# A change to a kernel

A Trainium2 kernel in Tile for eight cores. Each change is traced through the code before it is run; then its result is given, and at the end why.

## The inputs

From the reference program:

~~~python
D_MODEL = 1024
BATCH = 1
SEQ = 2048
DEPTH = 2
N_A_LAYERS = DEPTH // 2
N_B_LAYERS = DEPTH - N_A_LAYERS
CHUNK = 128
A_EXPAND = 2
A_WIDTH = A_EXPAND * D_MODEL
A_GROUPS = 16
A_GROUP_DIM = A_WIDTH // A_GROUPS
HEAD_DIM = 64
N_Q_HEADS = D_MODEL // HEAD_DIM
N_KV_HEADS = max(1, N_Q_HEADS // 8)
Q_PER_KV = N_Q_HEADS // N_KV_HEADS
B_WIDTH = N_Q_HEADS * HEAD_DIM
KV_WIDTH = N_KV_HEADS * HEAD_DIM
WINDOW = 128
ROPE_THETA = 10000.0
EPS = 1e-5
kernel_name = "yoco_gmlp_swa_sink_hybrid"
_drawn_inputs = setup_float32
def setup_float32(seed: int = 0) -> dict:
    key = jax.random.key(0)
    ks = jax.random.split(key, 20)
    f32 = jnp.float32
    nrm = lambda k, shp, sc: jax.random.normal(k, shp, f32) * sc
    return {
        "x": nrm(ks[0], (BATCH, SEQ, D_MODEL), 1.0),
        "a_norm_g": 1.0 + nrm(ks[1], (N_A_LAYERS, D_MODEL), 0.02),
        "a_w_in": nrm(ks[2], (N_A_LAYERS, D_MODEL, 3 * A_WIDTH), D_MODEL ** -0.5),
        "a_ln_g": 1.0 + nrm(ks[3], (N_A_LAYERS, A_WIDTH), 0.02),
        "a_ln_b": nrm(ks[4], (N_A_LAYERS, A_WIDTH), 0.02),
        "a_ws": nrm(ks[5], (N_A_LAYERS, A_GROUPS, CHUNK, CHUNK), 0.5 * CHUNK ** -0.5),
        "a_bs": 1.0 + nrm(ks[6], (N_A_LAYERS, A_GROUPS, CHUNK), 0.02),
        "a_w_out": nrm(ks[7], (N_A_LAYERS, A_WIDTH, D_MODEL), 0.5 * A_WIDTH ** -0.5),
        "kv_norm_g": 1.0 + nrm(ks[8], (D_MODEL,), 0.02),
        "w_kv": nrm(ks[9], (D_MODEL, 2 * KV_WIDTH), D_MODEL ** -0.5),
        "b_kv": nrm(ks[10], (2 * KV_WIDTH,), 0.02),
        "b_norm_g": 1.0 + nrm(ks[11], (N_B_LAYERS, D_MODEL), 0.02),
        "b_w_in": nrm(ks[12], (N_B_LAYERS, D_MODEL, 2 * B_WIDTH), D_MODEL ** -0.5),
        "b_bq": nrm(ks[13], (N_B_LAYERS, B_WIDTH), 0.02),
        "b_sinks": nrm(ks[14], (N_B_LAYERS, N_Q_HEADS), 1.0),
        "b_w_out": nrm(ks[15], (N_B_LAYERS, B_WIDTH, D_MODEL), B_WIDTH ** -0.5),
        "final_norm_g": 1.0 + nrm(ks[16], (D_MODEL,), 0.02),
    }
def setup_float32(seed=0):
    import zlib
    import numpy as np
    out = dict(_drawn_inputs(seed))
    spreads = {}
    factors = {'a_norm_g': 5.861,
     'a_ln_g': 8.0,
     'a_ln_b': 8.0,
     'a_bs': 8.0,
     'kv_norm_g': 8.0,
     'b_kv': 4.956,
     'b_norm_g': 8.0,
     'b_bq': 8.0,
     'b_sinks': 64.0,
     'final_norm_g': 8.179}
    for name, (base, spread) in spreads.items():
        noise = np.random.default_rng([zlib.crc32(name.encode()), seed]).standard_normal(out[name].shape)
        drawn = base * np.exp(spread * noise) if base else spread * noise
        out[name] = __import__('jax').numpy.asarray(drawn.astype(out[name].dtype))
    for name, factor in factors.items():
        out[name] = (out[name] * factor).astype(out[name].dtype)
    return out
def setup_inputs():
    return {k: jnp.asarray(v).astype(jnp.bfloat16) for k, v in setup_float32(0).items()}
~~~

## The kernel

This version passes the check below. Lines that stand in the diff are not repeated here, as marked.

~~~python
import ml_dtypes
import numpy as np
from concourse import bass, mybir
from concourse.libnrt import PhysicalAddress, get_dma_mask_from_physical, logical_to_physical_core_id
BF = mybir.dt.bfloat16
F32 = mybir.dt.float32
ALU = mybir.AluOpType
ACT = mybir.ActivationFunctionType
AX = mybir.AxisListType
EPS = 1e-5
NEG = -1.0e30
def input_shard_spec():
    return {"x": (None, ("core_a", "core_b", "hbm"), None)}
def _tables():
    pos = np.arange(2048, dtype=np.float32)
    inv = (np.float32(10000.0) ** (-np.arange(0, 64, 2, dtype=np.float32) / np.float32(64))).astype(np.float32)
    ang = (pos[:, None] * inv[None, :]).astype(np.float32)
    cos, sin = np.cos(ang), np.sin(ang)
    t = np.concatenate([cos, cos, -sin, sin], axis=1).astype(np.float32)
    t = t.reshape(8, 2, 128, 128).transpose(0, 2, 1, 3).reshape(8, 128, 256)
    neg = np.zeros((8, 128, 1), np.float32)
    neg[0] = NEG / 64
    return np.ascontiguousarray(np.concatenate([t, neg], axis=2))
def _masks():
    p, f = np.arange(128)[:, None], np.arange(128)[None, :]
    mc, mp, ml = (f >= p), (f < p), (f <= p)
    m = np.concatenate([np.tile(mc, (1, 4)), np.tile(mp, (1, 4)), ml], axis=1)
    return np.ascontiguousarray(m.astype(ml_dtypes.bfloat16))
def kernel(tc, ins, outs):
    with tc.manual_schedule(engines={mybir.EngineType.PE, mybir.EngineType.Activation, mybir.EngineType.DVE}):
        _kernel(tc, ins, outs)
def _kernel(tc, ins, outs):
    nc = tc.nc
    out = outs[0]
    table = nc.inline_tensor(_tables(), name="rope_table")
    eye_t = nc.inline_tensor(np.eye(128, dtype=ml_dtypes.bfloat16), name="eye_table")
    mask_t = nc.inline_tensor(_masks(), name="mask_table")
    with tc.tile_pool(name="const", bufs=1) as cp, tc.tile_pool(name="work", bufs=2) as wk, \
            tc.tile_pool(name="wts", bufs=13) as wp, \
            tc.tile_pool(name="ps", bufs=1, space=bass.MemoryType.PSUM) as pp:
        def bank(i, shape, dt=F32):
            return pp.tile(shape, dt, tag=f"b{i}", name=f"ps{i}")
# ... lines 43 to 52 stand in the diff
            nc.sync.dma_start(t[:], view[:, k0:k0 + 4, n0:n0 + 512])
            return t
        def wload_rows(view, f0):
            t = wp.tile([128, 2, 1024], BF, tag="w", name="wr")
            nc.sync.dma_start(t[:], view[:, f0:f0 + 2, :])
            return t
        Wv = []
        for nb in range(4):
            Wv.append([wload(wv, k0, 2048 + nb * 512) for k0 in (0, 4)])
            if nb == 1:
                ws = cp.tile([128, 16, 128], BF, name="ws", tag="T4a")
                nc.sync.dma_start(ws[:], ins["a_ws"][0].rearrange("g t s -> t g s"))
                bs_b = cp.tile([128, 2048], BF, name="bs_b", tag="T4c")
                nc.sync.dma_start(bs_b[:], ins["a_bs"][0].flatten().partition_broadcast(128))
        Wu, Wg = [], []
        for nb in range(4):
            Wg.append([wload(wv, k0, 4096 + nb * 512) for k0 in (0, 4)])
            Wu.append([wload(wv, k0, nb * 512) for k0 in (0, 4)])
        wov = ins["a_w_out"][0].rearrange("(k p) n -> p k n", p=128)
        Wo = [wload_rows(wov, f) for f in range(0, 16, 2)]
        wkv = cp.tile([128, 8, 256], BF, name="wkv")
        nc.sync.dma_start(wkv[:], ins["w_kv"][:].rearrange("(k p) n -> p k n", p=128))
        fg = cp.tile([128, 1024], BF, name="fg")
        nc.sync.dma_start(fg[:], ins["final_norm_g"][:].partition_broadcast(128))
        wbv = ins["b_w_in"][0].rearrange("(k p) n -> p k n", p=128)
        Wbq = [[wload(wbv, k0, nb * 512) for k0 in (0, 4)] for nb in range(2)]
        Wbg = [[wload(wbv, k0, 1024 + nb * 512) for k0 in (0, 4)] for nb in range(2)]
# ... lines 80 to 86 stand in the diff
        gl = cp.tile([48, 128], BF, name="gl")
        nc.gpsimd.dma_start(gl[16:32, :], ins["a_ln_g"][0].rearrange("(k p) -> k p", p=128))
# ... lines 89 to 94 stand in the diff
        nc.gpsimd.dma_start(bkvr[:], ins["b_kv"][:].rearrange("(o n) -> o n", o=1))
        sk = cp.tile([128, 16], BF, name="sk")
        nc.gpsimd.dma_start(sk[:], ins["b_sinks"][0].partition_broadcast(128))
# ... lines 98 to 111 stand in the diff
            nc.vector.tensor_scalar(t[:], src, scale, EPS, ALU.mult, ALU.add)
            nc.gpsimd.tensor_tensor(dst, t[:], mhalf[:], ALU.pow)
        ga_ps = bank(6, [128, 8], BF)
        nc.tensor.transpose(ga_ps[:], gla[:], ident[0:8, 0:8])
        ag = cp.tile([128, 8], F32, name="ag")
        nc.vector.tensor_copy(ag[:], ga_ps[:])
        ident_f = cp.tile([128, 128], F32, name="ident_f")
        xT = cp.tile([128, 8, 256], BF, name="xT", tag="T4d")
        rx = cp.tile([128, 2], F32, name="rx")
        ssx = [wk.tile([128, 1], F32, tag="ss", name="ss") for c in range(2)]
        for c in range(2):
            junk = wk.tile([128, 1024], BF, tag="junk", name="junk", bufs=1)
            nc.scalar.activation(junk[:], x[:, c, :], ACT.Square, accum_out=ssx[c][:])
            for hh in range(2):
                tp = bank(c * 2 + hh, [128, 4, 128], BF)
                for k in range(4):
                    kk = hh * 4 + k
                    nc.tensor.transpose(tp[:, k, :], x[:, c, kk * 128:(kk + 1) * 128], ident[:])
                nc.vector.tensor_tensor(xT[:, hh * 4:hh * 4 + 4, c * 128:(c + 1) * 128], tp[:], ag[:, hh * 4:hh * 4 + 4].unsqueeze(2).to_broadcast([128, 4, 128]), ALU.mult)
        vraw_ = cp.tile([128, 2, 2048], F32, name="vraw", tag="T16")
        vraw = [vraw_[:, c, :] for c in range(2)]
        vst = [cp.tile([128, 4, 6], F32, name=f"vst{c}") for c in range(2)]
        vh_ = cp.tile([128, 2, 2048], BF, name="vh", tag="T8b")
        vh = [vh_[:, c, :] for c in range(2)]
        wsT = cp.tile([128, 16, 128], BF, name="wsT", tag="T4b")
        Cc = cp.tile([128, 16, 128], F32, name="Cc", tag="T8a")
        rx2 = cp.tile([128, 2], F32, name="rx2")
        rb = cp.tile([128, 256], F32, name="rb")
# ... lines 140 to 151 stand in the diff
        nc.vector.tensor_copy(ident_f[:], ident[:])
        nc.vector.tensor_tensor(rx2[:], rx[:], rx[:], ALU.mult)
        dgs = []
        for c in range(2):
            dg = wk.tile([128, 128], F32, tag="dg", name="dg")
            nc.vector.tensor_scalar(dg[:], ident_f[:], rx[:, c:c + 1], None, ALU.mult)
            dgs.append(dg)
        vblock(1)
        rb_ps = bank(7, [128, 256])
        for c in range(2):
            nc.tensor.matmul(rb_ps[:, c * 128:(c + 1) * 128], ones_f[:], dgs[c][:], start=True, stop=True)
        nc.scalar.copy(rb[:], rb_ps[:])
        gt_ps = bank(6, [128, 48], BF)
        nc.tensor.transpose(gt_ps[:], gl[:], ident[0:48, 0:48])
        nc.vector.tensor_copy(gt[:], gt_ps[:])
        lng, lnb = gt[:, 16:32], gt[:, 32:48]
        nc.vector.tensor_scalar(gt32[:], gt[:, 0:16], 32.0, None, ALU.mult)
        bg, kvg = gt32[:, 0:8], gt32[:, 8:16]
        for h in range(2):
            tp = bank(4 + h, [128, 8, 128], BF)
            for g in range(8):
# ... lines 173 to 203 stand in the diff
                ps_u, ps_g = bank(i % 2, [128, 256]), bank(2 + i % 2, [128, 256])
                for k in range(8):
                    nc.tensor.matmul(ps_g[:], Wg[nb][k // 4][:, k % 4, co:co + 128], xT[:, k, :], start=(k == 0), stop=(k == 7))
                for k in range(8):
                    nc.tensor.matmul(ps_u[:], Wu[nb][k // 4][:, k % 4, co:co + 128], xT[:, k, :], start=(k == 0), stop=(k == 7))
                gs = wk.tile([128, 256], F32, tag="gs", name="gs")
# ... lines 210 to 221 stand in the diff
                nc.vector.scalar_tensor_tensor(s2[:], ps_s[:].rearrange("p (c t) -> p c t", c=2), lng[:, m:m + 1], Cc[:, m, :].unsqueeze(1).to_broadcast([128, 2, 128]), ALU.mult, ALU.add)
                s3 = wk.tile([128, 256], F32, tag="s3", name="s3", bufs=2)
                nc.gpsimd.tensor_tensor(s3[:], uss[m][:], rb[:], ALU.mult)
# ... lines 225 to 236 stand in the diff
        nc.gpsimd.tensor_scalar(fg32[:], fg[:], 32.0, None, ALU.mult)
        hres = [cp.tile([128, 1024], F32, name=f"hres{c}") for c in range(2)]
        hsp = cp.tile([128, 4, 1024], BF, name="hsp", tag="T8b")
        hhi, hlo = [hsp[:, c, :] for c in range(2)], [hsp[:, 2 + c, :] for c in range(2)]
# ... lines 241 to 253 stand in the diff
        def wa_mm(c, pss, f0, f1):
# ... lines 255 to 268 stand in the diff
                    kk = (q * 4 + k) * 128
# ... lines 270 to 278 stand in the diff
            p3 = ps.rearrange("p (h d) -> p h d", d=64)
            b3 = dst_b.rearrange("p (h d) -> p h d", d=64)
            nc.vector.tensor_tensor(dst_a.rearrange("p (h d) -> p h d", d=64), p3, cosb, ALU.mult)
            for hf in range(2):
                s_ = tab[:, c * 128 + 64 + hf * 32:c * 128 + 96 + hf * 32].unsqueeze(1).to_broadcast([128, n, 32])
                nc.vector.tensor_tensor(b3[:, :, hf * 32:hf * 32 + 32], p3[:, :, (1 - hf) * 32:(2 - hf) * 32], s_, ALU.mult)
        krs = {}
        def kv_mm(c):
            ps = bank(2, [128, 256])
            for k in range(8):
# ... lines 289 to 294 stand in the diff
            kr = wk.tile([128, 2, 2, 64], BF, tag="kr", name="kr")
            for d in range(2):
                nc.vector.tensor_tensor(kr[:, :, d, :], ra[:].rearrange("p (h d) -> p h d", d=64), rb_[:].rearrange("p (h d) -> p h d", d=64), ALU.add)
            krs[c] = kr
        def k_tr(c):
            tp = bank(3, [128, 2, 128], BF)
            for h in range(2):
                nc.tensor.transpose(tp[:, h, :], krs[c][:, h, :, :].rearrange("p a b -> p (a b)"), ident[:])
            nc.scalar.copy(kvb[1 + c][:, 0:256], tp[:].rearrange("p a b -> p (a b)"))
        sg_ = cp.tile([128, 2, 1024], F32, name="sg", tag="T8a")
        sg = [sg_[:, c] for c in range(2)]
        def gate(c, n):
            ps = bank(6 + n, [128, 512])
            for k in range(8):
                nc.tensor.matmul(ps[:], hTb[c][:, k, :], Wbg[n][k // 4][:, k % 4, :], start=(k == 0), stop=(k == 7))
            nc.scalar.activation(sg[c][:, n * 512:(n + 1) * 512], ps[:], ACT.Silu)
        qT_ = cp.tile([128, 4, 4, 128], BF, name="qT", tag="T4c")
        qT = [[qT_[:, 2 * c + n] for n in range(2)] for c in range(2)]
        qrs = {}
        def q_mm(c, n):
            ps = bank(6 + n, [128, 512])
# ... lines 316 to 321 stand in the diff
            qr = wk.tile([128, 512], BF, tag="qr", name="qr")
            nc.gpsimd.tensor_tensor(qr[:], a[:], b[:], ALU.add)
            qrs[c, n] = qr
        def q_tr(c, n, bk):
            tp = bank(bk, [128, 4, 128], BF)
            for j in range(4):
                nc.tensor.transpose(tp[:, j, :], qrs[c, n][:, j * 128:(j + 1) * 128], ident[:])
            nc.scalar.copy(qT[c][n][:], tp[:])
        yy = cp.tile([128, 4, 1024], BF, name="yy", tag="T8c")
        yB = [yy[:, c] for c in range(2)]
        units = [(c, n, hf) for c in (1, 0) for n in range(2) for hf in range(2)]
        st = {}
        def hs(t, n, hf):
            return t[:, n * 512:(n + 1) * 512].rearrange("p (j h d) -> p h j d", h=2, d=64)[:, hf, :, :]
        def scores(u):
            c, n, hf = units[u]
            prev, cur = kvb[c], kvb[c + 1]
            rows = slice(hf * 64, hf * 64 + 64)
            b0 = u % 2 * 2
            pps, cps = bank(b0, [128, 4, 128]), bank(b0 + 1, [128, 4, 128])
            for j in range(4):
                if c == 0:
                    nc.tensor.matmul(pps[:, j, :], ones[rows, 0:128], negr[rows, 0:128], start=True, stop=False)
# ... lines 345 to 360 stand in the diff
            P = wk.tile([128, 4, 128], BF, tag="P", name="P")
            dn = wk.tile([128, 4], F32, tag="dn", name="dn")
# ... lines 363 to 369 stand in the diff
            tp = bank(4, [128, 4, 128], BF)
            for j in range(4):
# ... lines 372 to 387 stand in the diff
            vp = kvb[c][:, 256 + n * 64:256 + n * 64 + 64]
            vc = kvb[c + 1][:, 256 + n * 64:256 + n * 64 + 64]
            o = bank(5, [128, 4, 64])
# ... lines 391 to 417 stand in the diff
                for arm in tc.SwitchCoreId([mybir.EngineType.Pool], n=512):
                    rank = arm.logical % 8
                    nxt = logical_to_physical_core_id(arm.logical - rank + (rank + 1) % 8, arm.node_id_4)
                    pa = PhysicalAddress.from_phys(nxt, node_id=arm.node_id_4)
                    mask = get_dma_mask_from_physical(arm.pa.phys, nxt)
                    cc.remote_dma(kvb[0][:], kvb[2][:], remote_sem=cc.sems[0], pid=pa.pnc, routing_id=pa.rid, dma_engine_mask=mask)
                    prv = logical_to_physical_core_id(arm.logical - rank + (rank + 7) % 8, arm.node_id_4)
                    cc.wait_inc(cc.sems[0], bin(get_dma_mask_from_physical(prv, arm.pa.phys)).count("1"), acquire=[kvb[0][:]])
            def store(c, parts):
                for arm in tc.SwitchCoreId([mybir.EngineType.Pool, mybir.EngineType.SP], n=512):
                    rank = arm.logical % 8
                    dstc = logical_to_physical_core_id(arm.logical - rank, arm.node_id_4)
                    if rank == 0:
                        nc.sync.dma_start(out[0, c * 128:(c + 1) * 128, :], fo[c][:])
                        tot = 0
                        for r in range(1, 8):
                            sp = logical_to_physical_core_id(arm.logical + r, arm.node_id_4)
                            tot += bin(get_dma_mask_from_physical(sp, dstc)).count("1")
                        dv = out[0].rearrange("(r c p) n -> c p r n", r=8, c=2)[c]
                        for s, n0, n1 in parts:
                            cc.wait_inc(cc.sems[s], tot, acquire=[gath[c][:, :, n0:n1]])
                            nc.sync.dma_start(dv[:, 1:8, n0:n1], gath[c][:, 1:8, n0:n1])
                    else:
                        pa = PhysicalAddress.from_phys(dstc, node_id=arm.node_id_4)
                        mask = get_dma_mask_from_physical(arm.pa.phys, dstc)
                        for s, n0, n1 in parts:
                            cc.remote_dma(gath[c][:, rank, n0:n1], fo[c][:, n0:n1], remote_sem=cc.sems[s], pid=pa.pnc, routing_id=pa.rid, dma_engine_mask=mask)
            def ps2(b0):
# ... lines 446 to 513 stand in the diff
~~~

## The check

Each version is built for the chip and then run in the instruction-level simulator with its race detector on. The run must end, and the outputs must be finite and agree with the reference within bounds. A version can fail by a data race, a semaphore race, a deadlock, NaN or inf, wrong values, a read of memory that it has not written, or a refusal by the build. The simulator fills memory that was never written with NaN and refuses most reads of bytes that still belong to an earlier tile. Tile gives a tile its slot at its first write; tiles of one tag take their slots in the order in which the code first writes them, while other ready work may be reordered; a deadlock over slots is found when the kernel is built.

## Change 1, to the kernel above

~~~diff
--- before.py
+++ after.py
@@ -43,10 +43,10 @@
         ident = cp.tile([128, 128], BF, name="ident")
         nc.scalar.dma_start(ident[:], eye_t[:, :])
         gla = cp.tile([8, 128], BF, name="gla")
-        nc.scalar.dma_start(gla[:], ins["a_norm_g"][0].rearrange("(k p) -> k p", p=128))
         x = cp.tile([128, 2, 1024], BF, name="x")
-        for c in range(2):
-            nc.sync.dma_start(x[:, c, :], ins["x"][0, c * 128:(c + 1) * 128, :])
+        nc.sync.dma_start(x[:, 0, :], ins["x"][0, 0:128, :])
+        nc.sync.dma_start(gla[:], ins["a_norm_g"][0].rearrange("(k p) -> k p", p=128))
+        nc.sync.dma_start(x[:, 1, :], ins["x"][0, 128:256, :])
         wv = ins["a_w_in"][0].rearrange("(k p) n -> p k n", p=128)
         def wload(view, k0, n0):
             t = wp.tile([128, 4, 512], BF, tag="w", name="w")
@@ -80,7 +80,6 @@
         wbo = ins["b_w_out"][0].rearrange("(k p) n -> p k n", p=128)
         Wbo = [wload_rows(wbo, f) for f in range(0, 8, 2)]
         masks = cp.tile([128, 1152], BF, name="masks")
-        nc.gpsimd.dma_start(masks[:], mask_t[:, :])
         mc4 = masks[:, 0:512].rearrange("p (j f) -> p j f", j=4)
         mp4 = masks[:, 512:1024].rearrange("p (j f) -> p j f", j=4)
         mc = masks[:, 0:128]
@@ -89,6 +88,7 @@
         nc.gpsimd.dma_start(gl[32:48, :], ins["a_ln_b"][0].rearrange("(k p) -> k p", p=128))
         nc.gpsimd.dma_start(gl[0:8, :], ins["b_norm_g"][0].rearrange("(k p) -> k p", p=128))
         nc.gpsimd.dma_start(gl[8:16, :], ins["kv_norm_g"][:].rearrange("(k p) -> k p", p=128))
+        nc.gpsimd.dma_start(masks[:], mask_t[:, :])
         bqr = cp.tile([1, 1024], BF, name="bqr")
         nc.gpsimd.dma_start(bqr[:], ins["b_bq"][:])
         bkvr = cp.tile([1, 256], BF, name="bkvr")
@@ -98,14 +98,16 @@
         tab = cp.tile([128, 257], F32, name="tab")
         pid = nc.gpsimd.partition_id()
         nc.gpsimd.dma_start(tab[:], table[bass.ds(pid, 1), :, :].rearrange("o p n -> (o p) n"))
+        mhalf = cp.tile([128, 1], F32, name="mhalf")
+        nc.vector.memset(mhalf[:], -0.5)
+        ones = cp.tile([128, 512], BF, name="ones")
+        nc.vector.memset(ones[:], 1.0)
         ones_f = cp.tile([128, 128], F32, name="ones_f")
         nc.vector.memset(ones_f[:], 1.0)
-        ones = cp.tile([128, 512], BF, name="ones")
-        nc.vector.memset(ones[:], 1.0)
-        mhalf = cp.tile([128, 1], F32, name="mhalf")
-        nc.vector.memset(mhalf[:], -0.5)
         warm = bank(7, [128, 512])
-        for _ in range(6):
+        silu_table = cp.tile([128, 1], F32, name="silu_table")
+        nc.scalar.activation(silu_table[:], mhalf[:], ACT.Silu)
+        for _ in range(5):
             nc.tensor.matmul(warm[:], ones[:, 0:128], ones[:], start=True, stop=True)
         def pow_rs(dst, src, scale):
             t = wk.tile([128, 1], F32, tag="pw", name="pw")
@@ -140,12 +142,14 @@
         gt = cp.tile([128, 48], F32, name="gt")
         gt32 = cp.tile([128, 16], F32, name="gt32")
         def vblock(nb):
+            pss = [bank(4 + c if nb == 0 else nb * 2 % 4 + c, [128, 512]) for c in range(2)]
+            for kh in ((0, 8),) if nb else ((0, 4), (4, 8)):
+                for c in range(2):
+                    for k in range(*kh):
+                        nc.tensor.matmul(pss[c][:], xT[:, k, c * 128:(c + 1) * 128], Wv[nb][k // 4][:, k % 4, :], start=(k == 0), stop=(k == 7))
             for c in range(2):
-                ps = bank(nb * 2 % 4 + c, [128, 512])
-                for k in range(8):
-                    nc.tensor.matmul(ps[:], xT[:, k, c * 128:(c + 1) * 128], Wv[nb][k // 4][:, k % 4, :], start=(k == 0), stop=(k == 7))
-                nc.scalar.copy(vraw[c][:, nb * 512:(nb + 1) * 512], ps[:])
-                nc.vector.bn_stats(vst[c][:, nb, :], ps[:])
+                nc.scalar.copy(vraw[c][:, nb * 512:(nb + 1) * 512], pss[c][:])
+                nc.vector.bn_stats(vst[c][:, nb, :], pss[c][:])
         vblock(0)
         for c in range(2):
             pow_rs(rx[:, c:c + 1], ssx[c][:], 1.0 / 1024)
@@ -173,31 +177,35 @@
                 nc.tensor.transpose(tp[:, g, :], ws[:, h * 8 + g, :], ident[:])
             nc.vector.tensor_tensor(wsT[:, h * 8:h * 8 + 8, :], tp[:], mc.unsqueeze(1).to_broadcast([128, 8, 128]), ALU.mult)
         vblock(2)
+        rss = {}
         for q in range(4):
-            rs = bank(4 + q, [128, 4, 128])
-            nc.tensor.matmul(rs[:].rearrange("p a b -> p (a b)"), ones[:, 0:128], wsT[:, q * 4:q * 4 + 4, :].rearrange("p a b -> p (a b)"), start=True, stop=True)
+            rss[q] = bank(4 + q, [128, 4, 128])
+            nc.tensor.matmul(rss[q][:].rearrange("p a b -> p (a b)"), ones[:, 0:128], wsT[:, q * 4:q * 4 + 4, :].rearrange("p a b -> p (a b)"), start=True, stop=True)
+        def make_cc(q):
             for g in range(4):
                 gi = q * 4 + g
-                nc.vector.scalar_tensor_tensor(Cc[:, gi, :], rs[:, g, :], lnb[:, gi:gi + 1], bs_b[:, gi * 128:(gi + 1) * 128], ALU.mult, ALU.add)
+                nc.vector.scalar_tensor_tensor(Cc[:, gi, :], rss[q][:, g, :], lnb[:, gi:gi + 1], bs_b[:, gi * 128:(gi + 1) * 128], ALU.mult, ALU.add)
+        for q in range(3):
+            make_cc(q)
         vblock(3)
+        mv = cp.tile([128, 2, 2], F32, name="mv")
         for c in range(2):
-            mv = wk.tile([128, 2], F32, tag="mv", name="mv")
-            nc.vector.bn_aggr(mv[:], vst[c][:].rearrange("p a b -> p (a b)"))
-            sv_ = wk.tile([128, 1], F32, tag="sv1", name="sv_")
-            nc.vector.tensor_tensor(sv_[:], mv[:, 1:2], rx2[:, c:c + 1], ALU.mult)
-            rv = wk.tile([128, 1], F32, tag="rv", name="rv")
-            pow_rs(rv[:], sv_[:], 1.0)
-            sc_ = wk.tile([128, 1], F32, tag="sc1", name="sc_")
-            nc.vector.tensor_tensor(sc_[:], rv[:], rx[:, c:c + 1], ALU.mult)
-            if c == 0:
-                nc.vector.tensor_scalar(vh[c][:], vraw[c][:], mv[:, 0:1], sc_[:], ALU.subtract, ALU.mult)
-            else:
-                nm = wk.tile([128, 1], F32, tag="nm", name="nm")
-                nc.vector.tensor_scalar(nm[:], mv[:, 0:1], sc_[:], -1.0, ALU.mult, ALU.mult)
-                nc.scalar.activation(vh[c][:], vraw[c][:], ACT.Identity, bias=nm[:], scale=sc_[:])
+            nc.vector.bn_aggr(mv[:, c, :], vst[c][:].rearrange("p a b -> p (a b)"))
+        sv_ = cp.tile([128, 2], F32, name="sv_")
+        nc.vector.tensor_tensor(sv_[:], mv[:, :, 1], rx2[:], ALU.mult)
+        nc.vector.tensor_scalar(sv_[:], sv_[:], EPS, None, ALU.add)
+        rv = cp.tile([128, 2], F32, name="rv")
+        nc.gpsimd.tensor_tensor(rv[:], sv_[:], mhalf[:].to_broadcast([128, 2]), ALU.pow)
+        sc_ = cp.tile([128, 2], F32, name="sc_")
+        nm = cp.tile([128, 1], F32, name="nm")
+        def make_vh():
+            nc.vector.tensor_tensor(sc_[:], rv[:], rx[:], ALU.mult)
+            nc.vector.tensor_scalar(nm[:], mv[:, 1, 0:1], sc_[:, 1:2], -1.0, ALU.mult, ALU.mult)
+            nc.vector.tensor_scalar(vh[0][:], vraw[0][:], mv[:, 0, 0:1], sc_[:, 0:1], ALU.subtract, ALU.mult)
+            nc.scalar.activation(vh[1][:], vraw[1][:], ACT.Identity, bias=nm[:], scale=sc_[:, 1:2])
         yT = cp.tile([128, 16, 256], BF, name="yT", tag="T8c")
         uss = {}
-        LAG = 2
+        LAG = 3
         for i in range(16 + LAG):
             if i < 16:
                 nb, co = i // 4, (i % 4) * 128
@@ -210,12 +218,16 @@
                 nc.vector.tensor_tensor(gs[:], ps_g[:], rb[:], ALU.mult)
                 sl = wk.tile([128, 256], F32, tag="sl", name="sl")
                 nc.scalar.activation(sl[:], gs[:], ACT.Silu)
-                us = wk.tile([128, 256], F32, tag="us", name="us", bufs=4)
+                us = wk.tile([128, 256], F32, tag="us", name="us", bufs=5)
                 nc.vector.tensor_tensor(us[:], ps_u[:], sl[:], ALU.mult)
                 uss[i] = us
+                if i == 0:
+                    make_vh()
+                if i == 1:
+                    make_cc(3)
             m = i - LAG
             if m >= 0:
-                ps_s = bank(4 + m % 2, [128, 256])
+                ps_s = bank(4 + (m + 2) % 4 if m < 14 else 4 + m % 2, [128, 256])
                 for c in range(2):
                     nc.tensor.matmul(ps_s[:, c * 128:(c + 1) * 128], vh[c][:, m * 128:(m + 1) * 128], wsT[:, m, :], start=True, stop=True)
                 s2 = wk.tile([128, 2, 128], F32, tag="s2", name="s2")
@@ -225,12 +237,10 @@
                 nc.vector.tensor_tensor(yT[:, m, :], s2[:].rearrange("p c t -> p (c t)"), s3[:], ALU.mult)
         mli = cp.tile([128, 4, 128], mybir.dt.int32, name="mli")
         nc.vector.tensor_copy(mli[:], masks[:, 1024:1152].unsqueeze(1).to_broadcast([128, 4, 128]))
-        sk8 = cp.tile([128, 16], F32, name="sk8")
+        skn = cp.tile([128, 16], F32, name="skn")
         for n in range(2):
             for hf in range(2):
-                nc.vector.tensor_scalar(sk8[:, n * 8 + hf * 4:n * 8 + hf * 4 + 4], sk[:, n * 8:n * 8 + 8].rearrange("p (j h) -> p h j", h=2)[:, hf, :], 8.0, None, ALU.mult)
-        sk1 = cp.tile([128, 16], F32, name="sk1")
-        nc.vector.tensor_scalar(sk1[:], sk8[:], 0.125, None, ALU.mult)
+                nc.vector.tensor_scalar(skn[:, n * 8 + hf * 4:n * 8 + hf * 4 + 4], sk[:, n * 8:n * 8 + 8].rearrange("p (j h) -> p h j", h=2)[:, hf, :], -1.0, None, ALU.mult)
         negr = cp.tile([128, 128], BF, name="negr")
         nc.vector.tensor_scalar(negr[:], ones[:, 0:128], tab[:, 256:257], None, ALU.mult)
         fg32 = cp.tile([128, 1024], F32, name="fg32", tag="T4e")
@@ -241,13 +251,15 @@
         hTk_ = cp.tile([128, 2, 8, 128], BF, name="hTk", tag="T4a")
         hTb_ = cp.tile([128, 2, 8, 128], BF, name="hTb", tag="T4b")
         hTk, hTb = [hTk_[:, c] for c in range(2)], [hTb_[:, c] for c in range(2)]
-        def rnorm32(dst, pss, base, hr):
+        def rnorm32(dst, pss, base, hr, after_first=None):
             s_ = [wk.tile([128, 1], F32, tag=f"ss{n}", name="ss") for n in range(2)]
             for n in range(2):
                 sl_ = slice(n * 512, n * 512 + 512)
                 nc.vector.tensor_tensor(hr[:, sl_], pss[n][:], base[:, sl_], ALU.add)
                 junk = wk.tile([128, 512], BF, tag="junk2", name="junk2")
                 nc.scalar.activation(junk[:], hr[:, sl_], ACT.Square, accum_out=s_[n][:])
+                if n == 0 and after_first is not None:
+                    after_first()
             t = wk.tile([128, 1], F32, tag="pw", name="pw")
             nc.vector.tensor_scalar(t[:], s_[0][:], s_[1][:], 1024 * EPS, ALU.add, ALU.add)
             nc.gpsimd.tensor_tensor(dst, t[:], mhalf[:], ALU.pow)
@@ -255,14 +267,17 @@
             for f in range(f0, f1):
                 for n in range(2):
                     nc.tensor.matmul(pss[n][:], yT[:, f, c * 128:(c + 1) * 128], Wo[f // 2][:, f % 2, n * 512:(n + 1) * 512], start=(f == 0), stop=(f == 15))
-        def hchain(c, pss):
-            r = wk.tile([128, 1], F32, tag="rh", name="r")
-            rnorm32(r[:], pss, x[:, c, :], hres[c])
+        rhs_ = {}
+        def hchain_a(c, pss):
+            rhs_[c] = wk.tile([128, 1], F32, tag="rh", name="r")
+            rnorm32(rhs_[c][:], pss, x[:, c, :], hres[c])
+        def hchain_b(c):
+            r = rhs_[c]
             for n in range(2):
                 sl_ = slice(n * 512, n * 512 + 512)
                 nc.scalar.activation(hhi[c][:, sl_], hres[c][:, sl_], ACT.Copy, scale=r[:])
                 nc.vector.scalar_tensor_tensor(hlo[c][:, sl_], hres[c][:, sl_], r[:], hhi[c][:, sl_], ALU.mult, ALU.subtract)
-        def transpose_h(c):
+        def transpose_h(c, k_first):
             for q in range(2):
                 tp = bank(q, [128, 4, 128])
                 for k in range(4):
@@ -270,9 +285,12 @@
                     nc.tensor.matmul(tp[:, k, :], hhi[c][:, kk:kk + 128], ident[:], start=True, stop=False)
                     nc.tensor.matmul(tp[:, k, :], hlo[c][:, kk:kk + 128], ident[:], start=False, stop=True)
                 sl_ = slice(q * 4, q * 4 + 4)
-                nc.vector.tensor_tensor(hTb[c][:, sl_, :], tp[:], bg[:, sl_].unsqueeze(2).to_broadcast([128, 4, 128]), ALU.mult)
-                for k in range(4):
-                    nc.scalar.activation(hTk[c][:, q * 4 + k, :], tp[:, k, :], ACT.Copy, scale=kvg[:, q * 4 + k:q * 4 + k + 1])
+                for which in ("kb" if k_first else "bk"):
+                    if which == "b":
+                        nc.vector.tensor_tensor(hTb[c][:, sl_, :], tp[:], bg[:, sl_].unsqueeze(2).to_broadcast([128, 4, 128]), ALU.mult)
+                    else:
+                        for k in range(4):
+                            nc.scalar.activation(hTk[c][:, q * 4 + k, :], tp[:, k, :], ACT.Copy, scale=kvg[:, q * 4 + k:q * 4 + k + 1])
         kvb = [cp.tile([128, 384], BF, name=f"kvb{i}") for i in range(3)]
         def rope(dst_a, dst_b, ps, n, c):
             cosb = tab[:, c * 128:c * 128 + 64].unsqueeze(1).to_broadcast([128, n, 64])
@@ -289,6 +307,9 @@
                 nc.tensor.matmul(ps[:], hTk[c][:, k, :], wkv[:, k, :], start=(k == 0), stop=False)
             nc.tensor.matmul(ps[:], ones[0:1, 0:128], bkvr[:], start=False, stop=True)
             nc.scalar.copy(kvb[1 + c][:, 256:384], ps[:, 128:256])
+            krs[c] = ps
+        def k_rope(c):
+            ps = krs[c]
             ra = wk.tile([128, 128], F32, tag="ka", name="ra")
             rb_ = wk.tile([128, 128], F32, tag="kb", name="rb_")
             rope(ra[:], rb_[:], ps[:, 0:128], 2, c)
@@ -316,6 +337,9 @@
             for k in range(8):
                 nc.tensor.matmul(ps[:], hTb[c][:, k, :], Wbq[n][k // 4][:, k % 4, :], start=(k == 0), stop=False)
             nc.tensor.matmul(ps[:], ones[0:1, 0:128], bqr[:, n * 512:(n + 1) * 512], start=False, stop=True)
+            qrs[c, n] = ps
+        def q_rope(c, n):
+            ps = qrs[c, n]
             a = wk.tile([128, 512], F32, tag="qa", name="qa")
             b = wk.tile([128, 512], F32, tag="qb", name="qb")
             rope(a[:], b[:], ps[:], 8, c)
@@ -345,16 +369,23 @@
                 nc.tensor.matmul(pps[:, j, :], qT[c][n][rows, j, :], prev[rows, n * 128:(n + 1) * 128], start=(c != 0), stop=True)
             for j in range(4):
                 nc.tensor.matmul(cps[:, j, :], qT[c][n][rows, j, :], cur[rows, n * 128:(n + 1) * 128], start=True, stop=True)
-            nc.vector.copy_predicated(pps[:].rearrange("p a b -> p (a b)"), mli[:].rearrange("p a b -> p (a b)"), cps[:].rearrange("p a b -> p (a b)"))
+            st[u] = dict(pps=pps, cps=cps)
+        def select(u):
+            s = st[u]
+            nc.vector.copy_predicated(s["pps"][:].rearrange("p a b -> p (a b)"), mli[:].rearrange("p a b -> p (a b)"), s["cps"][:].rearrange("p a b -> p (a b)"))
+        def rowmax(u):
+            s = st[u]
+            s["mx"] = wk.tile([128, 4], F32, tag="mx", name="mx")
+            nc.vector.reduce_max(s["mx"][:], s["pps"][:], AX.X)
+        def negmax(u):
+            c, n, hf = units[u]
+            s = st[u]
             s0 = n * 8 + hf * 4
-            mx = wk.tile([128, 4], F32, tag="mx", name="mx")
-            nc.vector.reduce_max(mx[:], pps[:], AX.X)
             nb = wk.tile([128, 4], F32, tag="nb", name="nb")
-            nc.vector.tensor_tensor(nb[:], mx[:], sk8[:, s0:s0 + 4], ALU.max)
-            nc.vector.tensor_scalar(nb[:], nb[:], -0.125, None, ALU.mult)
+            nc.vector.scalar_tensor_tensor(nb[:], s["mx"][:], -0.125, skn[:, s0:s0 + 4], ALU.mult, ALU.min)
             es = wk.tile([128, 4], F32, tag="es", name="es")
-            nc.vector.tensor_tensor(es[:], sk1[:, s0:s0 + 4], nb[:], ALU.add)
-            st[u] = dict(pps=pps, nb=nb, es=es)
+            nc.gpsimd.tensor_tensor(es[:], nb[:], skn[:, s0:s0 + 4], ALU.subtract)
+            s["nb"], s["es"] = nb, es
         def exps(u):
             c, n, hf = units[u]
             s = st[u]
@@ -363,7 +394,9 @@
             for j in range(4):
                 nc.scalar.activation(P[:, j, :], s["pps"][:, j, :], ACT.Exp, bias=s["nb"][:, j:j + 1], scale=0.125, accum_out=dn[:, j:j + 1])
             nc.scalar.activation(s["es"][:], s["es"][:], ACT.Exp)
-            s["P"], s["dn"] = P, dn
+            den = wk.tile([128, 4], F32, tag="den", name="den")
+            nc.gpsimd.tensor_tensor(den[:], dn[:], s["es"][:], ALU.add)
+            s["P"], s["den"] = P, den
         def p_tr(u):
             c, n, hf = units[u]
             s = st[u]
@@ -372,16 +405,23 @@
                 nc.tensor.transpose(tp[:, j, :], s["P"][:, j, :], ident[:])
             pr = wk.tile([128, 4, 128], BF, tag="pr", name="pr")
             nc.scalar.copy(pr[:], tp[:])
-            den = wk.tile([128, 4], F32, tag="den", name="den")
-            nc.vector.tensor_tensor(den[:], s["dn"][:], s["es"][:], ALU.add)
+            s["pr"] = pr
+        def recip(u):
+            c, n, hf = units[u]
+            s = st[u]
+            den = s["den"]
             nc.vector.reciprocal(den[:], den[:])
             sd = wk.tile([128, 4, 64], F32, tag="sd", name="sd")
             nc.gpsimd.tensor_tensor(sd[:], hs(sg[c], n, hf), den[:].unsqueeze(2).to_broadcast([128, 4, 64]), ALU.mult)
+            s["sd"] = sd
+        def pmask(u):
+            s = st[u]
+            pr = s["pr"]
             pTc = wk.tile([128, 4, 128], BF, tag="pTc", name="pTc")
             pTp = wk.tile([128, 4, 128], BF, tag="pTp", name="pTp")
             nc.vector.tensor_tensor(pTc[:], pr[:], mc4, ALU.mult)
             nc.vector.tensor_tensor(pTp[:], pr[:], mp4, ALU.mult)
-            s["pTc"], s["pTp"], s["sd"] = pTc, pTp, sd
+            s["pTc"], s["pTp"] = pTc, pTp
         def pv(u):
             c, n, hf = units[u]
             s = st[u]
@@ -391,27 +431,34 @@
             for j in range(4):
                 nc.tensor.matmul(o[:, j, :], s["pTp"][:, j, :], vp, start=True, stop=False)
                 nc.tensor.matmul(o[:, j, :], s["pTc"][:, j, :], vc, start=False, stop=True)
-            nc.vector.tensor_tensor(hs(yB[c], n, hf), o[:], s["sd"][:], ALU.mult)
+            s["o"] = o
+        def y_out(u):
+            c, n, hf = units[u]
+            s = st[u]
+            nc.vector.tensor_tensor(hs(yB[c], n, hf), s["o"][:], s["sd"][:], ALU.mult)
         yBT = [yy[:, 2 + c].rearrange("p (k r) -> p k r", k=8) for c in range(2)]
         fo_ = cp.tile([128, 2, 1024], BF, name="fo", tag="T4d")
         fo = [fo_[:, c] for c in range(2)]
-        def y_tr(c):
-            tp = bank(4, [128, 8, 128], BF)
-            for k in range(8):
-                nc.tensor.transpose(tp[:, k, :], yB[c][:, k * 128:(k + 1) * 128], ident[:])
-            nc.scalar.copy(yBT[c][:], tp[:])
-        def wb_mm(c, n):
-            ps = bank(6 + n, [128, 512])
-            for k in range(8):
+        def y_tr(c, n):
+            tp = bank(4, [128, 4, 128], BF)
+            for k in range(4):
+                kk = (n * 4 + k) * 128
+                nc.tensor.transpose(tp[:, k, :], yB[c][:, kk:kk + 128], ident[:])
+            nc.scalar.copy(yBT[c][:, n * 4:n * 4 + 4, :], tp[:])
+        def wb_mm(c, n, ps, k0, k1):
+            for k in range(k0, k1):
                 nc.tensor.matmul(ps[:], yBT[c][:, k, :], Wbo[k // 2][:, k % 2, n * 512:(n + 1) * 512], start=(k == 0), stop=(k == 7))
-            return ps
-        def final(c, pss):
+        fin = {}
+        def final_a(c, pss):
             h2 = wk.tile([128, 1024], F32, tag="h2", name="h2", bufs=1)
             r = wk.tile([128, 1], F32, tag="rh", name="r")
-            rnorm32(r[:], pss, hres[c], h2)
-            for n in range(2):
-                sl_ = slice(n * 512, n * 512 + 512)
-                nc.vector.scalar_tensor_tensor(fo[c][:, sl_], h2[:, sl_], r[:], fg32[:, sl_], ALU.mult, ALU.mult)
+            h2g = wk.tile([128, 512], F32, tag="h2g", name="h2g", bufs=1)
+            rnorm32(r[:], pss, hres[c], h2, lambda: nc.gpsimd.tensor_tensor(h2g[:], h2[:, 0:512], fg32[:, 0:512], ALU.mult))
+            fin[c] = h2, r, h2g
+        def final_b(c):
+            h2, r, h2g = fin[c]
+            nc.scalar.activation(fo[c][:, 0:512], h2g[:], ACT.Copy, scale=r[:])
+            nc.vector.scalar_tensor_tensor(fo[c][:, 512:1024], h2[:, 512:1024], r[:], fg32[:, 512:1024], ALU.mult, ALU.mult)
         gath = [cp.tile([128, 8, 1024], BF, name=f"gath{c}", tag=["T16", "gath1"][c]) for c in range(2)]
         with tc.collective(replica_groups=[list(range(8))], shared_outs=[kvb[0][:], gath[0][:], gath[1][:]], sems=4) as cc:
             def send_halo():
@@ -446,68 +493,90 @@
                 return [bank(b0 + n, [128, 512]) for n in range(2)]
             p1 = ps2(6)
             wa_mm(1, p1, 0, 16)
-            hchain(1, p1)
+            hchain_a(1, p1)
+            hchain_b(1)
             p0 = ps2(4)
             wa_mm(0, p0, 0, 13)
-            transpose_h(1)
+            transpose_h(1, False)
             wa_mm(0, p0, 13, 16)
-            hchain(0, p0)
+            hchain_a(0, p0)
             q_mm(1, 0)
+            q_rope(1, 0)
             kv_mm(1)
+            hchain_b(0)
+            k_rope(1)
             q_mm(1, 1)
+            q_rope(1, 1)
             k_tr(1)
             send_halo()
             q_tr(1, 0, 4)
-            transpose_h(0)
+            transpose_h(0, True)
             gate(1, 0)
             q_tr(1, 1, 5)
             kv_mm(0)
+            k_rope(0)
             gate(1, 1)
             k_tr(0)
+            gate(0, 0)
             scores(0)
-            scores(1)
-            gate(0, 0)
+            select(0)
             gate(0, 1)
+            rowmax(0)
+            negmax(0)
+            wbp = {}
+            def filler(t):
+                if t == 1:
+                    q_mm(0, 0)
+                    q_rope(0, 0)
+                elif t == 2:
+                    q_mm(0, 1)
+                    q_rope(0, 1)
+                elif t == 3:
+                    q_tr(0, 0, 4)
+                elif t == 4:
+                    q_tr(0, 1, 4)
+                elif t == 6:
+                    y_tr(1, 0)
+                    y_tr(1, 1)
+                    wbp[1] = ps2(6)
+                    wb_mm(1, 0, wbp[1][0], 0, 8)
+                elif t == 7:
+                    wb_mm(1, 1, wbp[1][1], 0, 8)
+                elif t == 8:
+                    final_a(1, wbp[1])
+                    y_tr(0, 0)
+                    wbp[0] = ps2(6)
+                    for n in range(2):
+                        wb_mm(0, n, wbp[0][n], 0, 4)
+                elif t == 9:
+                    final_b(1)
             exps(0)
-            exps(1)
-            p_tr(0)
-            scores(2)
-            q_mm(0, 0)
-            pv(0)
-            p_tr(1)
-            exps(2)
-            scores(3)
-            q_mm(0, 1)
-            pv(1)
-            p_tr(2)
-            exps(3)
-            q_tr(0, 0, 4)
-            scores(4)
-            pv(2)
-            p_tr(3)
-            exps(4)
-            q_tr(0, 1, 4)
-            scores(5)
-            pv(3)
-            p_tr(4)
-            exps(5)
-            y_tr(1)
-            scores(6)
-            f0 = wb_mm(1, 0)
-            pv(4)
-            p_tr(5)
-            exps(6)
-            scores(7)
-            f1 = wb_mm(1, 1)
-            pv(5)
-            p_tr(6)
-            exps(7)
-            pv(6)
-            p_tr(7)
-            pv(7)
-            final(1, [f0, f1])
-            store(1, [(1, 0, 1024)])
-            y_tr(0)
-            f0, f1 = wb_mm(0, 0), wb_mm(0, 1)
-            final(0, [f0, f1])
+            for t in range(1, 11):
+                if t < 8:
+                    scores(t)
+                    select(t)
+                if 0 <= t - 3:
+                    y_out(t - 3)
+                if t < 8:
+                    rowmax(t)
+                if 0 <= t - 1 < 8:
+                    recip(t - 1)
+                if t < 8:
+                    negmax(t)
+                filler(t)
+                if 0 <= t - 1 < 8:
+                    p_tr(t - 1)
+                if 0 <= t - 2 < 8:
+                    pv(t - 2)
+                if t < 8:
+                    exps(t)
+                if 0 <= t - 1 < 8:
+                    pmask(t - 1)
+                if t == 9:
+                    store(1, [(1, 0, 1024)])
+            y_tr(0, 1)
+            for n in range(2):
+                wb_mm(0, n, wbp[0][n], 4, 8)
+            final_a(0, wbp[0])
+            final_b(0)
             store(0, [(2, 0, 512), (3, 512, 1024)])
~~~

### Trace

1. Hunks in order.
 - Loads: `gla` moves to the SP queue between the two halves of `x`; the `masks` load moves behind the `gl` loads.
 - Constants: memsets are reordered; new `silu_table` [128,1] F32; five warm matmuls on bank 7.
 - `vblock`: block 0 moves to banks 4 and 5 with split k loops.
 - `rss`/`make_cc`: banks 4 to 7, with q=3 delayed. `mv`, `sv_`, `rv`, `sc_`, `nm` become const tiles; `make_vh` is delayed.
 - Main loop: LAG 3, `us` bufs 5, new `ps_s` banks.
 - `sk8`/`sk1` become `skn`. `rnorm32` takes a hook; `hchain`, rope, scores, p_tr, pv and final are split; new tag `h2g` (512 F32, bufs=1). `y_tr` and `wb_mm` work in halves.
 - The tail becomes a loop over t = 1..10 with `filler`.

2. Moved loads and memsets. `gla` is written on SP before the transpose into `ga_ps`. `masks` is first read through `mc` for `wsT`, after its DMA in the code. `mhalf` is memset before the Silu that reads it. Each read has its writer under the same name.

3. `vblock` banks. The xT transposes use 0 to 3, `ga_ps` 6, warm 7. Block 0 takes 4, 5; block 1 takes 2, 3; block 2 takes 0, 1; block 3 takes 2, 3. Does alternating c break accumulation? The two groups lie in different banks, and the Trainium skill's PSUM page limits what a first matmul clears to its own bank. For nb=0 the order is k 0..3 for c=0, then c=1, then k 4..7 for each; `start=(k == 0)` occurs once per bank. Sound.

4. Delayed `make_cc(3)`. `rss[3]` sits in bank 7. At i=1 it is read; `ps_s` for m=0 (i=3) is bank 6, and m=1 (i=4) is bank 7. The read is earlier on DVE than the reuse on PE. For m=13 the bank is 7, m=14 is 4, m=15 is 5; then `p1` takes 6, 7 and `p0` takes 4, 5, each after the readers. No slot cycle.

5. `make_vh` at i=0. First reader is m=0 at i=3. `rv` comes from Pool's pow over `sv_` with EPS added. `nm` = mean × sc × −1, and Identity gives raw × sc + nm, the same normalization as for c=0. `us`: tile i is written while i−3 is still to be read; four are live of five.

6. Rope splits. `krs[c] = ps` is read by `k_rope` before `krs[c] = kr`; `qrs` likewise. Bank 6 holds q_mm(1,0), read by q_rope(1,0) before gate(1,0); bank 7 holds q_mm(1,1), read before gate(1,1). Bank 4's `p0` is read in `hchain_a(0)` before q_tr(1,0,4). `hchain_b(0)` writes `hhi[0]`/`hlo[0]` before `transpose_h(0, True)`. The new order closes.

7. Tail loop, first trips. t=1: scores(1) in banks 2, 3; recip(0); filler q_mm(0,0) in bank 6; p_tr(0) in bank 4; exps(1); pmask(0). t=2: scores(2) reuses 0, 1 after exps(0); pv(0) in bank 5. t=3: y_out(0) reads bank 5 before pv(1) reuses it, and reads `sd`(0) before recip(2) needs that slot of two. q_tr(0,0,4) is copied out before p_tr(2).

8. Middle and last trips. t=4: scores(4) needs qT[0][0], written at t=3; scores(6) needs qT[0][1], written at t=4. t=6: y_out(3) comes before y_tr(1,1); banks 6, 7 are free since q_rope(0,1) at t=2. t=8: y_out(5) precedes y_tr(0,0), and final_a(1) reads 6, 7 before `wbp[0]` retakes them. t=9: final_b(1), then store(1), releasing `h2` and `h2g`. t=10: y_out(7), then y_tr(0,1) and k 4..7, continuing two groups in separate banks. No cycle appears.

9. Softmax algebra. `nb` = min(−0.125·mx, −sink) = −max(mx/8, sink); `es` = nb − (−sink). Correct. New Pool operands (`es`, `den`, `h2g`, `rv`) are all in SBUF, so the PSUM ban does not apply.

10. SBUF space: does everything fit? Const, bytes per partition:
 - ident, gla, gl, negr 1024; x 4096; T4a–T4e 20480; T16 16384; T8a–T8c 24576; gath1 16384.
 - wkv 4096; fg 2048; masks 2304; bqr 2048; bkvr 512; sk 32; tab 1028; ones 1024; ones_f, ident_f 1024.
 - ag 32; vst 192; rb 1024; gt, gt32 256; mli 2048; skn 64; hres 8192; kvb 2304; mhalf, silu_table, rx, rx2 24; mv, sv_, rv, sc_, nm 44.
 Total 111240.

11. Work pool: junk 2048; dg 1024; gs, sl, s2, s3 8192; us 5120; junk2 2048; ka, kb, kr 3072; qa, qb 8192; qr 2048; P, pr, pTc, pTp 8192; sd 2048; h2 4096; h2g 2048; five [128,4] tags 160; five [128,1] tags 40. Total 48328. Weights: 13 × 4096 = 53248. Raw sum 212816.

12. Limit: the Trainium skill's SBUF page gives 224 KiB active less 16 KiB of descriptor scratch, about 208 KiB, 212992 bytes. The raw sum leaves 176. Tiles are padded to 32 bytes per partition. Const padding: mhalf 28, silu_table 28, rx and rx2 48, tab 28, mv 16, sv_/rv/sc_ 72, nm 28, so 248. Work: ten slots of 4 bytes add 280, ten of 16 add 160. The padded sum is 213504, over by 512. Padding per tag instead of per slot still gives 213184, over by 192.

13. Does the old version disagree with that limit? Take off `us` 1024, `h2g` 2048, the five const statistics 160 and `silu_table` 32; add the old mv 64, four scalar tags 256 and one 64-byte sink tile: 210624, which fits. So the growth from `bufs=5` and `h2g` crosses the stated limit. The page says "≈208 KiB", so the margin of a few hundred bytes carries some doubt.

14. Weighing. Order, banks, slots and values close in every traced trip. The only fault is the space total, met at build time before anything runs and the same on every schedule. Forecast: the build is expected to refuse for lack of SBUF; should the usable size be slightly larger, a pass is expected, with `make_cc(3)` against bank 7 the riskiest access, closed by `if i == 1:`.

Verdict before the run: the build refuses it (chance of passing: 42 in 100).

### Result

The version was refused by the build.

~~~text
ValueError: Not enough space for pool "wts" with 52 kb per partition, max_allocated=0 in MemoryType.SB. There was 51.34375 kb per partition left
Pool allocated at kernel.py:51
~~~

## Trying a fix

Steps 12 and 13 found it: pool "wts" needs 52 kb, 51.34375 kb were left, so 672 bytes lack where step 12 counted 512. The new tag `h2g` alone holds 2048. Sharing tag `qa`, idle since `q_rope(0, 1)`, supplies them and keeps `bufs=5`.

~~~diff
--- before.py
+++ after.py
@@ -453,5 +453,5 @@
             h2 = wk.tile([128, 1024], F32, tag="h2", name="h2", bufs=1)
             r = wk.tile([128, 1], F32, tag="rh", name="r")
-            h2g = wk.tile([128, 512], F32, tag="h2g", name="h2g", bufs=1)
+            h2g = wk.tile([128, 512], F32, tag="qa", name="h2g")
             rnorm32(r[:], pss, hres[c], h2, lambda: nc.gpsimd.tensor_tensor(h2g[:], h2[:, 0:512], fg32[:, 0:512], ALU.mult))
             fin[c] = h2, r, h2g
~~~

`h2g` has the shape and dtype of `a`, so tag `qa` does not grow and 2048 bytes come free: 1376 remain after the missing 672. The new risk is the slot order. The last `a` is read by the Pool add of `q_rope(0, 1)` at t=2, and `h2g` is first written at t=8, so no cycle arises. The build never reached the run, so a fault in the reordered tail could still show; steps 3 to 9 hold. Chance of passing: 84 in 100.

The patched version passed the check.

The run confirms that `h2g` in tag `qa` frees enough space for pool "wts" and that the reordered tail passes the check; the patched version was not run on a chip. It cures the fault for the check and keeps `bufs=5`. It gives up only separate slots, since in the two slots of `qa` the two `h2g` tiles now wait for the two `a` tiles last read at t=1 and t=2. Setting `us` to `bufs=4` is another place: step 5 counts four live tiles.

## Why change 1 failed

The rule comes from the message: a pool must fit whole in the bytes left per partition. Here 13 buffers of 4096 bytes in `wts` must fit beside everything in the pools opened before it. Before the change these lines were protected only by a margin. The growth is 2880 bytes, that is 1024 for `bufs=5` and 2048 for `h2g`, less a net 192 for small tiles, and the earlier kernel had about 2208 bytes to spare.

On a chip. The build refuses this version, so no program exists and nothing reaches a chip.

The trace in hindsight. Step 12 decided it, with step 13 naming the right growth, `bufs=5` and `h2g`. The limit came from an approximate page value, which step 13 admits. The result settles the doubt left open there and in step 14: the space left for `wts` was not larger, but 160 bytes less than the padded count gives; no printed line says whether the usable size or a tile not counted makes the difference. The pass of the patched version agrees with the order, bank and slot checks of steps 2 to 9. No second fault showed.

To carry over. When a change to a nearly full kernel raises `bufs` or adds a tag, add up every pool in bytes with each slot padded to 32, and treat a margin of a few hundred bytes under "≈208 KiB" as unproven. Then count how many tiles are really live, and look for an idle tag of the same size, before paying for another buffer.
